# A change to a kernel

A Trainium2 kernel in Tile. Each change is traced through the code before it is run; then its result is given, and at the end why.

## The inputs

From the reference program:

~~~python
D_MODEL = 1024
BATCH = 1
SEQ = 512
DEPTH = 2
GRID_W = 64
CTX_LEN = 256
N_MIXERS = 4
MIX_CONV = 0
MIX_POOL = 1
MIX_MLA = 2
MIX_CHUNK = 3
BRANCH = D_MODEL
EPS = 1e-6
CONV_WIDTH = 31
POOL_WINDOWS = (2, 4, 8, 16)
POOL_GROUP = BRANCH // len(POOL_WINDOWS)
MLA_HEADS = D_MODEL // 128
MLA_NOPE = 128
MLA_ROPE = 64
MLA_V = 128
MLA_Q_RANK = 3 * D_MODEL // 8
MLA_KV_RANK = D_MODEL // 4
MLA_KVC = MLA_KV_RANK + MLA_ROPE
MLA_SCALE = (MLA_NOPE + MLA_ROPE) ** -0.5
ROPE_THETA = 10000.0
Q_BLOCK = 128
CHUNK = 128
CHUNK_GROUPS = 8
CHUNK_GC = BRANCH // CHUNK_GROUPS
DEPTH_2 = 1
SB_HEADS = 16
SB_HEAD_DIM = 64
SB_WIDTH = SB_HEADS * SB_HEAD_DIM
RET_HEADS = 4
RET_QK_DIM = 256
RET_V_DIM = 2 * RET_QK_DIM
RET_QK_WIDTH = RET_HEADS * RET_QK_DIM
RET_V_WIDTH = RET_HEADS * RET_V_DIM
N_BRANCH = 2
BLOCK = 128
D_FF = -(-8 * D_MODEL // (3 * 256)) * 256
ROPE_BASE = 10000.0
N_MOD = 6
IN_WIDTH = 3 * SB_WIDTH + 2 * RET_QK_WIDTH + 2 * RET_V_WIDTH + N_BRANCH * D_MODEL
def setup_inputs(seed=0):
    out = dict(first_inputs(seed))
    for name, value in second_inputs(seed + 1).items():
        if name != "x":
            out[name + "_2"] = value
    return out
def setup_inputs(seed=0):
    import zlib
    import numpy as np
    out = dict(_drawn_inputs(seed))
    spreads = {}
    factors = {'norm_g': 3.2,
     'b_mod': 5.792,
     'cv_db': 8.0,
     'cv_ln_g': 7.122,
     'cv_ln_b': 8.0,
     'pl_scale': 5.311,
     'g_norm1_2': 13.561,
     'b_branch_2': 62.926,
     'g_norm2_2': 13.07,
     'g_final_2': 8.145}
    for name, (base, spread) in spreads.items():
        noise = np.random.default_rng([zlib.crc32(name.encode()), seed]).standard_normal(out[name].shape)
        drawn = base * np.exp(spread * noise) if base else spread * noise
        out[name] = jnp.asarray(drawn.astype(out[name].dtype))
    for name, factor in factors.items():
        out[name] = (out[name] * factor).astype(out[name].dtype)
    return out
~~~

## The kernel

This version passes the check below.

~~~python
from contextlib import ExitStack
import numpy as np
import concourse.bass as bass
from concourse import mybir
from concourse._compat import with_exitstack
F32 = mybir.dt.float32
F32R = mybir.dt.float32r
AF = mybir.ActivationFunctionType
ALU = mybir.AluOpType
P = 128
T = 512
D = 1024
KC = D // P
DFF = 2816
NF = DFF // P
TAPS = 31
HALO = TAPS // 2
EPS = 1e-6
WINDOWS = (2, 4, 8, 16)
RET_HEADS = 4
BIG = -float(2.0 ** 100)
WIDE = T + 2 * 16
GB = 8
VEC = {}
_n = 0
for _name, _w in (
    ("norm_g0", 8), ("norm_g1", 8), ("b_mod0", 24), ("b_mod1", 24), ("dw", 8 * TAPS), ("db", 8), ("dwe", 256), ("dbe", 8),
    ("ln_g", 8), ("ln_b", 8), ("pl_scale", 8), ("b_ada", 48), ("g1", 8), ("g2", 8), ("gf", 8),
    ("b_br", 16),
):
    VEC[_name] = _n
    _n += _w
NVEC = _n
def of(name, pairs):
    return [(name, k, m) for k, m in pairs]
def blocks_m_major(ms, ks):
    return [(k, m) for m in ms for k in ks]
def blocks_k_major(ms, ks):
    return [(k, m) for k in ks for m in ms]
K8 = range(KC)
CV_FIRST = [0, 8, 1, 9, 2, 10]
CV_REST = [m for i in range(3, 8) for m in (i, 8 + i)] + list(range(16, 24))
TAIL = blocks_k_major(range(6), K8) + blocks_m_major((6, 7), K8)
GRP = [(k, 2 * g + m) for g in range(4) for m in range(2) for k in (2 * g, 2 * g + 1)]
SBQ, SBK, SBV, RQ, RK, RV, RG, BRS, BRR = 0, 8, 16, 24, 32, 40, 56, 72, 80
def wide(base, n=4):
    return [(k, base + i) for k in K8 for i in range(n)]
SB_ORDER = "q0 k0 q1 k1 v0 q2 k2 q3 k3 v1 q4 k4 q5 k5 v2 q6 k6 q7 k7 v3".split()
def in2(name, i):
    if name == "v":
        return wide(SBV + 2 * i, 2)
    if name in "qk":
        return blocks_m_major(((SBQ if name == "q" else SBK) + i,), K8)
    if name == "rqk":
        return blocks_m_major((RQ + 2 * i, RQ + 2 * i + 1, RK + 2 * i, RK + 2 * i + 1), K8)
    if name == "rv":
        return wide(RV + 4 * i)
    if name == "rg":
        return blocks_m_major(range(RG + 4 * i, RG + 4 * i + 4), K8)
    return blocks_m_major(range(BRS, BRS + 16), K8)
BLOCKS = of("cv_w_in", blocks_k_major(CV_FIRST, K8) + blocks_m_major(CV_REST, K8)) + of("cv_w_out", TAIL)
BLOCKS += of("pl_w_in", blocks_m_major(range(16), K8)) + of("pl_w_grp", GRP) + of("pl_w_out", TAIL)
for _w in SB_ORDER:
    BLOCKS += of("w_in_2", in2(_w[0], int(_w[1:])))
for _h in range(RET_HEADS):
    if _h == 0:
        BLOCKS += of("w_in_2", in2("rqk", 0) + in2("rg", 0) + in2("rv", 0))
        BLOCKS += of("w_proj_sb_2", blocks_m_major(K8, K8))
    else:
        BLOCKS += of("w_in_2", in2("rv", _h) + in2("rg", _h))
    BLOCKS += of("w_in_2", in2("rqk", _h + 1) if _h + 1 < RET_HEADS else in2("br", 0))
    BLOCKS += of("w_proj_ret_2", blocks_m_major(K8, range(4 * _h, 4 * _h + 4)))
BLOCKS += of("w_out_2", TAIL)
for _i in range(NF):
    BLOCKS += of("w_ffn_in_2", blocks_m_major((_i, NF + _i), K8))
BLOCKS += of("w_ffn_out_2", blocks_m_major(range(8), range(NF)))
LEAD = 2
@with_exitstack
def body(ctx: ExitStack, tc, ap, out):
    nc = tc.nc
    PS = bass.MemoryType.PSUM
    const = ctx.enter_context(tc.tile_pool(name="const", bufs=1))
    wst = ctx.enter_context(tc.tile_pool(name="wst", bufs=4))
    wsp = ctx.enter_context(tc.tile_pool(name="wsp", bufs=3))
    hp = ctx.enter_context(tc.tile_pool(name="hp", bufs=16))
    tiny = ctx.enter_context(tc.tile_pool(name="tiny", bufs=4))
    psm = ctx.enter_context(tc.tile_pool(name="psm", bufs=2, space=PS))
    psr = ctx.enter_context(tc.tile_pool(name="psr", bufs=2, space=PS))
    uid = [0]
    def nm(p):
        uid[0] += 1
        return f"{p}{uid[0]}"
    class Phase:
        def __init__(self, name, bufs):
            self.stack, self.name = ExitStack(), name
            self.pool = {}
            for t, n in bufs.items():
                kw = {"space": PS} if t in "zd" else {}
                self.pool[t] = self.stack.enter_context(tc.tile_pool(name=f"{name}_{t}", bufs=n, reuse_waits="tile", **kw))
        def close(self):
            self.stack.close()
    phase = [Phase("A", {"y": 5, "e": 9, "p": 3, "dg": 4, "v": 2, "c": 9, "a": 22, "g": 2, "z": 2, "d": 2})]
    def at(tag="a", dt=F32, n=T):
        return phase[0].pool[tag].tile([P, n], dt, tag=tag, name=nm(tag))
    def ht():
        return hp.tile([P, T], F32R, tag="h", name=nm("h"))
    def pm():
        return psm.tile([P, T], F32, tag="m", name=nm("m"))
    def pz():
        return at("z")
    def pr():
        return psr.tile([P, T], F32, tag="r", name=nm("r"))
    def f(x):
        return x.bitcast(F32)
    mm = nc.tensor.matmul
    V, A, G = nc.vector, nc.scalar, nc.gpsimd
    HALF = (slice(0, 64), slice(64, 128))
    vec = const.tile([P, NVEC], F32, name="vec")
    ident = const.tile([P, P], F32, name="ident")
    x = []
    with tc.high_priority(offset=10000):
        for k in range(KC):
            t = const.tile([P, T], F32, name=nm("x"))
            nc.sync.dma_start(out=t, in_=ap["xt"][k])
            x.append(t)
        nc.sync.dma_start(out=ident, in_=ap["cst"][:, 0:P])
        nc.sync.dma_start(out=vec, in_=ap["vec"])
    def vc(name, i, n=1):
        return vec[:, VEC[name] + i:VEC[name] + i + n]
    def silu_c(name):
        t = const.tile([P, D], F32, tag="cb", name=nm("cb"))
        nc.sync.dma_start(out=t, in_=ap[name].broadcast_to((P, D)))
        A.activation(out=t, in_=t, func=AF.Silu)
        return t
    with tc.high_priority(offset=10000):
        cb = [silu_c("c")]
    cst = at()
    nc.scalar.dma_start(out=cst, in_=ap["cst"])
    cstr = const.tile([P, 4 * P], F32R, name="cstr")
    V.tensor_copy(out=cstr, in_=cst)
    identr, tri, upper, mask = (cstr[:, i * P:(i + 1) * P] for i in range(4))
    ones1 = const.tile([P, 1], F32, name="ones1")
    V.memset(ones1, 1.0)
    avg = const.tile([P, P], F32, name="avg")
    V.memset(avg, 1.0 / P)
    halfn = const.tile([P, 4], F32, name="halfn")
    V.memset(halfn, -0.5)
    mod = const.tile([P, 96], F32, name="mod")
    b1 = const.tile([P, 32], F32, name="b1")
    V.tensor_scalar(out=b1[:, 0:8], in0=vc("b_mod0", 8, 8), scalar1=1.0, scalar2=None, op0=ALU.add)
    V.tensor_scalar(out=b1[:, 8:16], in0=vc("b_mod1", 8, 8), scalar1=1.0, scalar2=None, op0=ALU.add)
    V.tensor_scalar(out=b1[:, 16:24], in0=vc("b_ada", 8, 8), scalar1=1.0, scalar2=None, op0=ALU.add)
    V.tensor_scalar(out=b1[:, 24:32], in0=vc("b_ada", 32, 8), scalar1=1.0, scalar2=None, op0=ALU.add)
    def bias_of(j):
        if j < 24:
            return b1[:, j - 8:j - 7] if 8 <= j < 16 else vc("b_mod0", j)
        if j < 48:
            j -= 24
            return b1[:, j:j + 1] if 8 <= j < 16 else vc("b_mod1", j)
        j -= 48
        if 8 <= j < 16:
            return b1[:, j + 8:j + 9]
        if 32 <= j < 40:
            return b1[:, j - 8:j - 7]
        return vc("b_ada", j)
    done, pace = [0], [0]
    def gemv():
        i = done[0]
        if i >= 96:
            return
        done[0] += 1
        if i == 48:
            cb.append(silu_c("c_2"))
        j = MOD_ORDER[i]
        with tc.high_priority(offset=3000):
            t = at("g", F32, D) if "g" in phase[0].pool else wst.tile([P, D], F32, tag="w", name=nm("gw"))
            nc.sync.dma_start(out=t, in_=ap["wmod"][j])
        V.tensor_tensor_reduce(
            out=t, in0=t, in1=cb[-1], scale=1.0, scalar=bias_of(j),
            op0=ALU.mult, op1=ALU.add, accum_out=mod[:, j:j + 1])
    def need(n):
        while done[0] < n:
            gemv()
    at_block, loaded, groups = [0], [0], {}
    def group(g):
        while loaded[0] <= min(g + LEAD, len(BLOCKS) // GB - 1):
            n = loaded[0]
            loaded[0] += 1
            for _ in range(pace[0]):
                gemv()
            w = wst.tile([P, GB * P], F32, tag="w", name=nm("w"))
            with tc.high_priority(offset=3000):
                nc.sync.dma_start(out=w, in_=ap["weights"][n])
            hi = wsp.tile([P, GB * P], F32R, tag="hi", name=nm("whi"))
            lo = wsp.tile([P, GB * P], F32R, tag="lo", name=nm("wlo"))
            A.copy(out=hi, in_=w)
            V.tensor_sub(out=lo, in0=w, in1=f(hi))
            groups[n] = hi, lo
        return groups[g]
    def block(i, n=1):
        g, r = divmod(at_block[0] + i, GB)
        hi, lo = group(g)
        return hi[:, r * P:(r + n) * P], lo[:, r * P:(r + n) * P]
    def mm3(o, l, r, first, last):
        mm(o, l[0], r[0], start=first, stop=False)
        mm(o, l[0], r[1], start=False, stop=False)
        mm(o, l[1], r[0], start=False, stop=last)
    def cols(hl, a, b):
        return hl[0][:, a:b], hl[1][:, a:b]
    turn = [0]
    def acc():
        turn[0] += 1
        return pm() if turn[0] % 2 else pz()
    def lin(src, ms, kn, evac, halves=False, acc=acc):
        if not halves:
            for m in ms:
                o = acc()
                for k in range(kn):
                    mm3(o, block(0), src[k], k == 0, k == kn - 1)
                    at_block[0] += 1
                evac(m, o, 0, T)
            return
        for a in (0, T // 2):
            b = a + T // 2
            for i, m in enumerate(ms):
                o = acc()
                for k in range(kn):
                    mm3(o[:, a:b], block(i * kn + k), cols(src[k], a, b), k == 0, k == kn - 1)
                evac(m, o, a, b)
        at_block[0] += len(ms) * kn
    def lin_k(src, ms, kn, evac):
        os = [pm() if i < 2 else at("d") if i > 3 and "d" in phase[0].pool else pz() for i in range(len(ms))]
        for k in range(kn):
            s = src(k) if callable(src) else src[k]
            for i in range(len(ms)):
                mm3(os[i], block(0), s, k == 0, k == kn - 1)
                at_block[0] += 1
        for i, m in enumerate(ms):
            evac(m, os[i], 0, T)
    def split(src, scale=None, into=None, tag="a"):
        hi, lo = into or (at(tag, F32R), at(tag, F32R))
        if scale is None:
            A.copy(out=hi, in_=src)
            V.tensor_sub(out=lo, in0=src, in1=f(hi))
        else:
            A.mul(out=hi, in_=src, mul=scale)
            V.scalar_tensor_tensor(out=lo, in0=src, scalar=scale, in1=f(hi), op0=ALU.mult, op1=ALU.subtract)
        return hi, lo
    def split_in(t, a=0, b=T, into=None, eng=None, n=T, tag="a"):
        hi, lo = into or (at(tag, F32R, n), at(tag, F32R, n))
        V.tensor_copy(out=hi[:, a:b], in_=t[:, a:b])
        (eng or V).tensor_tensor(out=lo[:, a:b], in0=t[:, a:b], in1=f(hi[:, a:b]), op=ALU.subtract)
        return hi, lo
    class Stat:
        def __init__(self, eng):
            self.n, self.acc, self.eng = 0, None, eng
        def add(self, t):
            self.n += 1
            if self.n == 1:
                self.acc = t
                return
            n = self.acc
            self.eng.tensor_tensor(out=n, in0=self.acc, in1=t, op=ALU.add)
    def colsum(ps, c0, tiles, a, b):
        for j in range(a // P, b // P):
            for i, t in enumerate(tiles):
                mm(ps[:, c0 + j:c0 + j + 1], t[:, j * P:(j + 1) * P], ones1, start=i == 0, stop=i == len(tiles) - 1)
    def bcast(ps, r, a, b):
        for j in range(a // P, b // P):
            mm(ps[:, j * P:(j + 1) * P], r[:, j:j + 1].to_broadcast([P, P]), ident, start=True, stop=True)
    def rsqrt_mean(sq, n, a, b, rb, meanwhile=None):
        j0, j1 = a // P, b // P
        c = pr()
        colsum(c, 0, sq, a, b)
        v = tiny.tile([P, 4], F32, tag="v", name=nm("v"))
        V.tensor_scalar(out=v[:, j0:j1], in0=c[:, j0:j1], scalar1=1.0 / n, scalar2=EPS, op0=ALU.mult, op1=ALU.add)
        r = tiny.tile([P, 4], F32, tag="r", name=nm("r"))
        G.tensor_tensor(out=r[:, j0:j1], in0=v[:, j0:j1], in1=halfn[:, j0:j1], op=ALU.pow)
        if meanwhile:
            next(meanwhile)
        bcast(rb, r, a, b)
    class Norm:
        def __init__(self, gcol, shcol, tag, eng=G, n=5):
            self.g, self.sh, self.tag = gcol, shcol, tag
            self.sum, self.n = Stat(eng), n
            self.tail = {}
            self.h = {}
        def chunk(self, m, a, b):
            if m < self.n:
                t = at(self.tag)
                A.activation(out=t, in_=x[m], func=AF.Square)
                self.sum.add(t)
                return
            if m not in self.tail:
                self.tail[m] = at(self.tag)
            A.activation(out=self.tail[m][:, a:b], in_=x[m][:, a:b], func=AF.Square)
        def stat(self, a, b):
            self.rb = pr()
            rsqrt_mean([self.sum.acc, *self.tail.values()], D, a, b, self.rb)
        def finish(self, a, b):
            self.stat(a, b)
            for k in range(KC):
                self.make(k, a, b)
        def make(self, k, a, b, pool=False):
            if k not in self.h:
                self.h[k] = (ht(), ht())
            hi, lo = self.h[k]
            t = at(self.tag)[:, a:b]
            V.scalar_tensor_tensor(out=t, in0=x[k][:, a:b], scalar=self.g(k), in1=self.rb[:, a:b], op0=ALU.mult, op1=ALU.mult)
            A.activation(out=hi[:, a:b], in_=t, func=AF.Identity, bias=self.sh(k))
            if pool:
                A.activation(out=t, in_=t, func=AF.Identity, bias=self.sh(k))
                G.tensor_tensor(out=lo[:, a:b], in0=t, in1=f(hi[:, a:b]), op=ALU.subtract)
            else:
                V.scalar_tensor_tensor(out=lo[:, a:b], in0=t, scalar=self.sh(k), in1=f(hi[:, a:b]), op0=ALU.add, op1=ALU.subtract)
    geff = const.tile([P, 32], F32, name="geff")
    def make_geff(i, gname, sccol, k0=0, n=8):
        V.tensor_tensor(out=geff[:, 8 * i + k0:8 * i + k0 + n], in0=vc(gname, k0, n), in1=mod[:, sccol + k0:sccol + k0 + n], op=ALU.mult)
    n0 = Norm(lambda k: geff[:, k:k + 1], lambda k: mod[:, k:k + 1], "c")
    sq = []
    for k in range(KC):
        t = at("c")
        A.activation(out=t, in_=x[k], func=AF.Square)
        if k % 2:
            G.tensor_tensor(out=sq[-1], in0=sq[-1], in1=t, op=ALU.add)
        else:
            sq.append(t)
    n0.rb = pr()
    rsqrt_mean(sq, D, 0, T, n0.rb)
    dwr, dws = at("a", F32R, 256), at("a")
    A.copy(out=dwr, in_=vc("dwe", 0, 256))
    V.tensor_copy(out=dws[:, 0:256], in_=f(dwr))
    V.tensor_sub(out=dws[:, 256:512], in0=vc("dwe", 0, 256), in1=f(dwr))
    diag = const.tile([P, P // 2], F32, name="diag")
    V.tensor_tensor(out=diag, in0=ident[:, 0:P // 2], in1=ident[:, P // 2:P], op=ALU.add)
    def diagonals(i, g, n, eng):
        res = []
        for s in range(2):
            t = at("a" if i == ON_PE[0] else "dg", F32R)
            c = 256 * s + 64 * ON_PE.index(i) + 32 * g + 8 * n
            eng.tensor_tensor(
                out=t.rearrange("p (a b) -> p a b", a=8),
                in0=diag.unsqueeze(1).to_broadcast([P, 8, P // 2]),
                in1=dws[:, c:c + 8].unsqueeze(2).to_broadcast([P, 8, P // 2]), op=ALU.mult)
            res.append(t)
        return res
    early = []
    def h0(k):
        need(2 * k + 2)
        make_geff(0, "norm_g0", 8, k, 1)
        n0.make(k, 0, T, True)
        early.append(diagonals(ON_PE[0], k // 4, k % 4, G))
        return n0.h[k]
    WY = T + 2 * HALO
    H2 = T // 2
    WE = H2 + 16
    ytile, yc, cv = {}, {}, {}
    pending = {}
    sums = pr()
    summed = [0]
    shift = []
    def tap(i, j):
        c = VEC["dw"] + i * TAPS + j
        return vec[:, c:c + 1]
    def conv_vector(chunks):
        ys = [ytile.pop(i) for i in chunks]
        for i in chunks:
            cv[i] = at("d")
        for j in range(TAPS):
            for y, i in zip(ys, chunks):
                if j == 0:
                    V.tensor_scalar(out=cv[i], in0=y[:, 0:T], scalar1=tap(i, 0), scalar2=vc("db", i), op0=ALU.mult, op1=ALU.add)
                else:
                    V.scalar_tensor_tensor(out=cv[i], in0=y[:, j:j + T], scalar=tap(i, j), in1=cv[i], op0=ALU.mult, op1=ALU.add)
            yield
    def conv_pool(i):
        y, o = ytile.pop(i), at("v")
        A.activation(out=o, in_=y[:, 0:T], func=AF.Identity, scale=tap(i, 0), bias=vc("db", i))
        for j in range(1, TAPS):
            p = at("p")
            A.mul(out=p, in_=y[:, j:j + T], mul=tap(i, j))
            G.tensor_tensor(out=o, in0=o, in1=p, op=ALU.add)
            if j == TAPS - 1:
                cv[i] = o
            yield
    def conv_tensor(i):
        ys, o = ytile.pop(i), pz()
        for g in range(2):
            for n in range(4):
                dg = early.pop(0) if early else diagonals(i, g, n, G if i in DIAG_POOL else V)
                for j in range(4):
                    q = 15 - 4 * n - j
                    r = ys[g][0][:, q:q + H2], ys[g][1][:, q:q + H2]
                    mm3(o[:, g * H2:(g + 1) * H2], cols(dg, j * P, j * P + P), r, q == 15 and g == 0, q == 0 and g == 1)
                if g == 1 and n == 3:
                    cv[i] = o
                yield
    def conv_end(i, psum):
        v = cv.pop(i)
        if not shift:
            c = v
            if psum:
                c = at("c")
                A.copy(out=c, in_=v)
            m = pr()
            mm(m, avg, c, start=True, stop=True)
            s = at("a")
            A.copy(out=s, in_=m)
            shift.append(s)
        t = at("c")
        if i in ON_PE:
            for g in range(2):
                for p in range(2):
                    r = HALF[p]
                    V.scalar_tensor_tensor(
                        out=t[HALF[g], p:T:2], in0=v[r, g * H2:(g + 1) * H2], scalar=vc("dbe", 2 * ON_PE.index(i) + g)[r, :],
                        in1=shift[0][r, p:T:2], op0=ALU.add, op1=ALU.subtract)
        else:
            V.tensor_sub(out=t, in0=v, in1=shift[0])
        yc[i] = t
        q = at("c")
        A.activation(out=q, in_=t, func=AF.Square)
        for c, w in enumerate((t, q)):
            for j in range(4):
                mm(sums[:, 4 * c + j:4 * c + j + 1], w[:, j * P:(j + 1) * P], ones1, start=summed[0] == 0, stop=summed[0] >= 56, skip_group_check=True)
                summed[0] += 1
    def ev_in(m, o, a, b):
        if m < 8:
            pending[m] = o
            return
        if m < 16:
            i = m - 8
            s = at()
            A.activation(out=s, in_=o, func=AF.Sigmoid)
            v = pending.pop(i)
            if i in ON_PE:
                ytile[i] = []
                for g in range(2):
                    y = at("e", F32, WE)
                    V.memset(y[:, 0:8], 0.0)
                    V.memset(y[:, 7 + H2:WE], 0.0)
                    for p in range(2):
                        V.tensor_tensor(out=y[HALF[p], 7 + p:7 + p + H2], in0=v[HALF[g], p:T:2], in1=s[HALF[g], p:T:2], op=ALU.mult)
                    ytile[i].append(split_in(y, 0, WE, n=WE, tag="e"))
                return
            y = at("y", F32, WY)
            V.memset(y[:, 0:HALO], 0.0)
            V.memset(y[:, HALO + T:WY], 0.0)
            V.tensor_tensor(out=y[:, HALO:HALO + T], in0=v, in1=s, op=ALU.mult)
            ytile[i] = y
            return
        t = at()
        A.activation(out=t, in_=o, func=AF.Silu)
        pending[m] = t
    def chain(make, chunks):
        for i in chunks:
            yield from make(i)
    running = {"P": chain(conv_pool, ON_POOL), "E": chain(conv_tensor, ON_PE), "V": conv_vector(ON_DVE)}
    def advance(kind, n):
        for _ in range(n):
            next(running[kind], 0)
    with tc.manual_schedule(engines={mybir.EngineType.Activation, mybir.EngineType.Pool}):
        lin_k(h0, CV_FIRST, KC, ev_in)
        for act in PLAN:
            kind, i = act[0], int(act[1:])
            if kind == "l":
                lin(n0.h, (i,), KC, ev_in)
                advance("P", 4)
                advance("V", 2)
            elif kind == "s":
                for _ in range(i):
                    advance("E", 1)
                    advance("P", 1)
                advance("V", i // 2)
            elif kind in "PV":
                advance(kind, i)
            elif kind == "+":
                pace[0] = i
            else:
                conv_end(i, kind == "A")
    need(24)
    st = sums
    mean = tiny.tile([P, 4], F32, tag="v", name=nm("mean"))
    V.tensor_scalar(out=mean, in0=st[:, 0:4], scalar1=1.0 / D, scalar2=None, op0=ALU.mult)
    msq = tiny.tile([P, 4], F32, tag="v2", name=nm("msq"))
    V.tensor_tensor(out=msq, in0=mean, in1=mean, op=ALU.mult)
    var = tiny.tile([P, 4], F32, tag="v3", name=nm("var"))
    V.scalar_tensor_tensor(out=var, in0=st[:, 4:8], scalar=1.0 / D, in1=msq, op0=ALU.mult, op1=ALU.subtract)
    V.tensor_scalar(out=var, in0=var, scalar1=EPS, scalar2=None, op0=ALU.add)
    rl = tiny.tile([P, 4], F32, tag="r", name=nm("rl"))
    G.tensor_tensor(out=rl, in0=var, in1=halfn, op=ALU.pow)
    mr = tiny.tile([P, 4], F32, tag="r2", name=nm("mr"))
    V.scalar_tensor_tensor(out=mr, in0=mean, scalar=-1.0, in1=rl, op0=ALU.mult, op1=ALU.mult)
    rb, mb = pr(), pr()
    bcast(rb, rl, 0, T)
    bcast(mb, mr, 0, T)
    def z0(k):
        t = yc.pop(k)
        V.tensor_tensor(out=t, in0=t, in1=rb, op=ALU.mult)
        V.tensor_tensor(out=t, in0=t, in1=mb, op=ALU.add)
        A.activation(out=t, in_=t, func=AF.Silu, scale=vc("ln_g", k), bias=vc("ln_b", k))
        (V if k < 2 else G).tensor_tensor(out=t, in0=t, in1=pending.pop(16 + k), op=ALU.mult)
        return split_in(t)
    def residual(gate, norm):
        def ev(m, o, a, b):
            V.scalar_tensor_tensor(out=x[m][:, a:b], in0=o[:, a:b], scalar=gate(m), in1=x[m][:, a:b], op0=ALU.mult, op1=ALU.add)
            if norm is not None:
                norm.chunk(m, a, b)
                if m == 7:
                    norm.finish(a, b)
        return ev
    zs = [None] * KC
    def z0c(k):
        zs[k] = z0(k)
        return zs[k]
    pace[0] = 2
    n1 = Norm(lambda k: geff[:, 8 + k:9 + k], lambda k: mod[:, 24 + k:25 + k], "c")
    ev = residual(lambda m: mod[:, 16 + m:17 + m], n1)
    lin_k(z0c, range(6), KC, ev)
    need(40)
    make_geff(1, "norm_g1", 32)
    pace[0] = 1
    lin(zs, (6, 7), KC, ev, halves=True)
    cnt = []
    for i in range(4):
        t = at("v" if i < 2 else "p")
        nc.scalar.dma_start(out=t, in_=ap["cnt"][i])
        cnt.append(t)
    pooled, sg = {}, {}
    def pool_chunk(m, v):
        w = WINDOWS[m // 2]
        W = T + 16
        cur, n = v, 1
        while n < w:
            s = at("y", F32, W)
            G.tensor_tensor(out=s[:, 0:W - 2 * n + 1], in0=cur[:, 0:W - 2 * n + 1], in1=cur[:, n:W - n + 1], op=ALU.add)
            cur, n = s, 2 * n
        t = at("c")
        G.tensor_tensor(out=t, in0=cur[:, 8 - w // 2:8 - w // 2 + T], in1=cnt[m // 2], op=ALU.mult)
        V.tensor_sub(out=t, in0=t, in1=v[:, 8:8 + T])
        pooled[m] = split_in(t)
    vt = {}
    def ev_pl(m, o, a, b):
        if m < 8:
            if m not in vt:
                vt[m] = at("y", F32, T + 16)
                V.memset(vt[m][:, 0:8], 0.0)
                V.memset(vt[m][:, 8 + T:16 + T], 0.0)
            A.copy(out=vt[m][:, 8 + a:8 + b], in_=o[:, a:b])
            if b == T:
                pool_chunk(m, vt.pop(m))
        else:
            t = at()
            A.activation(out=t, in_=o, func=AF.Silu)
            sg[m - 8] = t
    lin(n1.h, (0, 1), KC, ev_pl, halves=True)
    lin(n1.h, range(2, 16), KC, ev_pl)
    need(64)
    make_geff(2, "g1", 56)
    z1 = [None] * KC
    def ev_g(m, o, a, b):
        t = at("c")
        V.scalar_tensor_tensor(out=t, in0=o, scalar=vc("pl_scale", m), in1=sg.pop(m), op0=ALU.mult, op1=ALU.mult)
        z1[m] = split_in(t)
    for g in range(4):
        lin([pooled[2 * g], pooled[2 * g + 1]], (2 * g, 2 * g + 1), 2, ev_g)
    n2 = Norm(lambda k: geff[:, 16 + k:17 + k], lambda k: mod[:, 48 + k:49 + k], "c")
    ev = residual(lambda m: mod[:, 40 + m:41 + m], n2)
    lin_k(z1, range(6), KC, ev)
    lin(z1, (6, 7), KC, ev, halves=True)
    phase[0].close()
    phase[0] = Phase("B", {"o": 8, "s": 22, "a": 24, "z": 4})
    h = n2.h
    BANKS = ([(0, 0, T)], [(1, 0, T - P), (3, T - P, P)], [(2, 0, 2 * P)])
    WHERE = {j: (n, off, w) for n, bank in enumerate(BANKS) for j, off, w in bank}
    q_, k_, v_, osb = {}, {}, {}, []
    def lin_in(m):
        o = pm()
        for k in range(KC):
            mm3(o, block(0), h[k], k == 0, k == KC - 1)
            at_block[0] += 1
            if k == KC // 2 - 1:
                yield
        return o
    def sb_lin(w):
        i = int(w[1:])
        if w[0] == "v":
            v_[i] = [at("a", F32R) for _ in range(4)]
            for j in range(4):
                o = pm()
                for k in range(KC):
                    wh, wl = block(2 * k, 2)
                    hh, hl = cols(h[k], j * P, j * P + P)
                    mm(o[:, 0:2 * P], hh, wh, start=k == 0, stop=False)
                    mm(o[:, 0:2 * P], hh, wl, start=False, stop=False)
                    mm(o[:, 0:2 * P], hl, wh, start=False, stop=k == KC - 1)
                t = v_[i][j].rearrange("p (h s d) -> p h s d", h=4, s=2)
                split(o[:, 0:2 * P].rearrange("p (h d) -> p h d", h=4), into=(t[:, :, 0, :], t[:, :, 1, :]))
                if j == 3:
                    at_block[0] += 2 * KC
                yield
            return
        o = yield from lin_in((SBQ if w[0] == "q" else SBK) + i)
        if w[0] == "q":
            q_[i] = sb_q(o)
        else:
            k_[i] = sb_k(o)
        yield
    def sb_q(o):
        res = []
        for a, b in (HALF, HALF[::-1]):
            t = at("a", F32R)
            A.mul(out=t[a], in_=o[a], mul=0.125)
            V.scalar_tensor_tensor(out=t[b], in0=o[a], scalar=0.125, in1=f(t[a]), op0=ALU.mult, op1=ALU.subtract)
            res.append(t)
        return res
    def sb_k(o):
        res, lo = [], at("a", F32R)
        for a, b in (HALF, HALF[::-1]):
            t = at("a", F32R)
            A.copy(out=t[a], in_=o[a])
            V.tensor_sub(out=lo[a], in0=o[a], in1=f(t[a]))
            V.tensor_copy(out=t[b], in_=f(t[a]))
            res.append(t)
        return res, lo
    def sb_scores(hd):
        i, r = hd // 2, HALF[hd % 2]
        q, kh, kl = q_[i][hd % 2], k_[i][0][hd % 2], k_[i][1]
        zs, sp = {}, {}
        for n in (1, 2, 0):
            bank = BANKS[n]
            z = pz() if n < 2 else pr()
            w = bank[-1][1] + bank[-1][2]
            for bi, (j, off, wj) in enumerate(bank):
                o = z[:, off:off + wj]
                mm(o, kh[:, j * P:j * P + P], q[:, j * P:T], start=bi == 0, stop=False, skip_group_check=True)
                mm(o, kl[r, j * P:j * P + P], q[r, j * P:T], start=False, stop=False, skip_group_check=True)
            if len(bank) == 2:
                m2 = z.rearrange("p (a b) -> p a b", a=4)[:, 0:4:3, :]
                mm(m2, identr, mask.unsqueeze(1).to_broadcast([P, 2, P]), start=False, stop=True, skip_group_check=True)
            else:
                mm(z[:, 0:P], identr, mask, start=False, stop=True, skip_group_check=True)
            zs[n] = z, w
        ts = {}
        for n, (z, w) in zs.items():
            t = at("s")
            V.tensor_scalar(out=t[:, 0:w], in0=z[:, 0:w], scalar1=40.0, scalar2=None, op0=ALU.min)
            A.activation(out=t[:, 0:w], in_=t[:, 0:w], func=AF.Exp)
            A.activation(out=t[:, 0:w], in_=t[:, 0:w], func=AF.Ln, bias=1.0)
            V.tensor_tensor(out=t[:, 0:w], in0=z[:, 0:w], in1=t[:, 0:w], op=ALU.max)
            ts[n] = t
            for j in {1: (), 2: (2, 1), 0: (0,)}[n]:
                (n1, o1, w1), (n2, o2, w2) = WHERE[j], WHERE[j + 1]
                t1 = ts[n1][:, o1 + P:o1 + w1]
                V.tensor_tensor(out=t1, in0=t1, in1=ts[n2][:, o2:o2 + w2], op=ALU.add)
            for n1 in {1: (), 2: (2, 1), 0: (0,)}[n]:
                sp[n1] = split_in(ts[n1], 0, zs[n1][1], eng=G, tag="s")
        return zs, sp
    def sb_weights(zs, sp):
        for part in range(2):
            for n, (z, w) in zs.items():
                mm(z[:, 0:w], tri, sp[n][part][:, 0:w], start=False, stop=True, skip_group_check=True)
            for j in (2, 1, 0):
                (n1, o1, w1), (n2, o2, w2) = WHERE[j], WHERE[j + 1]
                mm(zs[n1][0][:, o1 + P:o1 + w1], upper, sp[n2][part][:, o2:o2 + w2], start=False, stop=True, skip_group_check=True)
        aa = {}
        for n, (z, w) in zs.items():
            e = at("s")
            A.activation(out=e[:, 0:w], in_=z[:, 0:w], func=AF.Exp)
            aa[n] = split_in(e, 0, w, eng=G, tag="s")
        return aa
    def sb_out(hd, aa):
        i, r = hd // 2, HALF[hd % 2]
        o = pm()
        for j in range(4):
            n, off, w = WHERE[j]
            v = v_[i // 2][j][:, hd % 4 * P:hd % 4 * P + P]
            for p in range(2):
                mm(o[:, j * P:T], v, aa[n][p][:, off:off + w], start=j == 0 and p == 0, stop=j == 3 and p == 1)
        if hd % 2 == 0:
            osb.append(at("o"))
        t = osb[i][r, :]
        A.copy(out=t, in_=o[HALF[1 - hd % 2], :])
        V.tensor_tensor(out=t, in0=o[r, :], in1=t, op=ALU.add)
    rot = []
    def ret_qk(hd):
        if not rot:
            for i in range(2):
                rot.append(at("s"))
                nc.scalar.dma_start(out=rot[i], in_=ap["rot"][i])
        res = []
        for base in (RQ, RK):
            m = [at("s") for _ in range(4)]
            for c in range(2):
                o = yield from lin_in(base + 2 * hd + c)
                for i in range(2):
                    V.tensor_tensor(out=m[2 * i + c], in0=o, in1=rot[(i + c) % 2], op=ALU.mult)
                if c == 1:
                    G.tensor_tensor(out=m[0], in0=m[0], in1=m[1], op=ALU.subtract)
                    G.tensor_tensor(out=m[2], in0=m[2], in1=m[3], op=ALU.add)
                    res.append((split_in(m[0]), split_in(m[2])))
                yield
        ret_in[hd] = res
    ret_in = {}
    def fill_all():
        for w in SB_ORDER:
            yield from sb_lin(w)
        yield from ret_qk(0)
        for e in range(4):
            o = yield from lin_in(RG + e)
            gate0.append(at("s"))
            V.tensor_copy(out=gate0[-1], in_=o)
            yield
    gate0 = []
    fill = fill_all()
    def go(n):
        for _ in range(n):
            next(fill, 0)
    pace[0] = 0
    go(4)
    tc.keep_in_program_order(A.preload_act_table_set("natural_log_exp_and_others"))
    cur = [sb_scores(0), sb_scores(1)]
    go(8)
    last = None
    for hd in range(16):
        if last:
            sb_out(*last)
        last = hd, sb_weights(*cur.pop(0))
        go(1)
        if hd < 14:
            cur.append(sb_scores(hd + 2))
        go(2 if hd < 12 else 3 if hd < 15 else 1)
    sb_out(*last)
    go(99)
    pace[0] = 1
    def ret_gate(hd):
        sg = []
        def ev(m, o, a, b):
            t = at("s")
            A.activation(out=t, in_=o, func=AF.Silu)
            sg.append(t)
        lin(h, range(RG + 4 * hd, RG + 4 * hd + 4), KC, ev)
        return sg
    def lin_tok():
        os = [pm() if j < 2 else pz() for j in range(4)]
        for k in range(KC):
            wh, wl = block(0, 4)
            at_block[0] += 4
            for j, o in enumerate(os):
                hh, hl = cols(h[k], j * P, j * P + P)
                mm(o, hh, wh, start=k == 0, stop=False)
                mm(o, hh, wl, start=False, stop=False)
                mm(o, hl, wh, start=False, stop=k == KC - 1)
        return [split(o) for o in os]
    def ret_scores(hd, q, k_):
        dec = at("s")
        nc.scalar.dma_start(out=dec, in_=ap["dec"][hd])
        sc = {}
        for bank in BANKS:
            z = pz()
            n = bank[-1][1] + bank[-1][2]
            for bi, (j, off, w) in enumerate(bank):
                o = z[:, off:off + w]
                for c in range(2):
                    kl, ql = cols(k_[c], j * P, j * P + P), cols(q[c], j * P, T)
                    mm(o, kl[0], ql[0], start=bi == 0 and c == 0, stop=False, skip_group_check=True)
                    mm(o, kl[0], ql[1], start=False, stop=False, skip_group_check=True)
                    mm(o, kl[1], ql[0], start=False, stop=c == 1, skip_group_check=True)
            t = at("s")
            for j, off, w in bank:
                V.tensor_tensor(out=t[:, off:off + w], in0=z[:, off:off + w], in1=dec[:, 0:w], op=ALU.mult)
            s = split_in(t, 0, n, tag="s")
            for j, off, w in bank:
                sc[j] = cols(s, off, off + w)
        return sc
    def ret_out(sc, v, sg, meanwhile):
        sq = Stat(G)
        oo = []
        for e in range(4):
            o = pz()
            for j in range(4):
                vl = cols(v[j], e * P, e * P + P)
                mm(o[:, j * P:T], vl[0], sc[j][0], start=j == 0, stop=False)
                mm(o[:, j * P:T], vl[0], sc[j][1], start=False, stop=False)
                mm(o[:, j * P:T], vl[1], sc[j][0], start=False, stop=j == 3)
            oo.append(at("s"))
            V.tensor_copy(out=oo[e], in_=o)
            q2 = at("s")
            A.activation(out=q2, in_=o, func=AF.Square)
            sq.add(q2)
        rb = pr()
        next(meanwhile)
        rsqrt_mean([sq.acc], 512, 0, T, rb, meanwhile)
        for e in range(4):
            V.tensor_tensor(out=oo[e], in0=oo[e], in1=rb, op=ALU.mult)
            G.tensor_tensor(out=oo[e], in0=oo[e], in1=sg[e], op=ALU.mult)
        res = [split_in(t) for t in oo]
        for _ in meanwhile:
            pass
        return res
    def ev_sb(m, o, a, b):
        psb[m] = at()
        A.copy(out=psb[m], in_=o)
    def ev_ret(m, o, a, b):
        if m not in pret:
            pret[m] = at("o")
            A.copy(out=pret[m], in_=o)
        else:
            V.tensor_tensor(out=pret[m], in0=o, in1=pret[m], op=ALU.add)
    gret, merged = {}, [None] * KC
    def ev_br(m, o, a, b):
        t = at("s")
        A.activation(out=t, in_=o, func=AF.Sigmoid, bias=vc("b_br", m - BRS))
        if m < BRR:
            G.tensor_tensor(out=psb[m - BRS], in0=t, in1=psb[m - BRS], op=ALU.mult)
        else:
            gret[m - BRR] = t
    def ev_last(m, o, a, b):
        t = pret.pop(m)
        V.tensor_tensor(out=t, in0=o, in1=t, op=ALU.add)
        V.tensor_tensor(out=t, in0=t, in1=gret.pop(m), op=ALU.mult)
        V.tensor_tensor(out=t, in0=t, in1=psb.pop(m), op=ALU.add)
        merged[m] = split_in(t)
    def ret_branches():
        for m in range(BRS, BRS + 16):
            lin(h, (m,), KC, ev_br)
            yield
    def pairwise(steps):
        for i, _ in enumerate(steps):
            if i % 2:
                yield
    psb, pret = {}, {}
    for hd in range(RET_HEADS):
        q, k_ = ret_in.pop(hd)
        if hd == 0:
            osb = [split_in(osb[i], into=(at("o" if i else "s", F32R), at("s", F32R))) for i in range(KC)]
        v = lin_tok()
        sc = ret_scores(hd, q, k_)
        if hd == 0:
            lin(osb, range(8), KC, ev_sb)
            sg = gate0
            for t in sg:
                tc.keep_in_program_order(A.activation(out=t, in_=t, func=AF.Silu))
        else:
            sg = ret_gate(hd)
        res = ret_out(sc, v, sg, pairwise(ret_qk(hd + 1)) if hd < RET_HEADS - 1 else ret_branches())
        del sc, v, sg
        if hd < RET_HEADS - 1:
            lin(res, range(8), 4, ev_ret)
        else:
            lin(res, range(8), 4, ev_last)
    need(96)
    make_geff(3, "g2", 80)
    n3 = Norm(lambda k: geff[:, 24 + k:25 + k], lambda k: mod[:, 72 + k:73 + k], "s")
    ev = residual(lambda m: mod[:, 64 + m:65 + m], n3)
    lin_k(merged, range(6), KC, ev)
    lin(merged, (6, 7), KC, ev, halves=True)
    phase[0].close()
    phase[0] = Phase("C", {"c": 9, "a": 44, "z": 4})
    h = n3.h
    u2 = [None] * NF
    sil = {}
    def ev_f(m, o, a, b):
        if m < NF:
            if m not in sil:
                sil[m] = at("c")
            A.activation(out=sil[m][:, a:b], in_=o[:, a:b], func=AF.Silu)
            return
        i = m - NF
        t = sil[i]
        V.tensor_tensor(out=t[:, a:b], in0=o[:, a:b], in1=t[:, a:b], op=ALU.mult)
        u2[i] = split_in(t, a, b, u2[i])
    lin(h, (0, NF), KC, ev_f, halves=True)
    for i in range(1, NF):
        lin(h, (i, NF + i), KC, ev_f)
    fin = Norm(None, None, "c")
    def fin_finish(a, b):
        fin.stat(a, b)
        for k in range(KC):
            t = at("c")
            V.scalar_tensor_tensor(out=t[:, a:b], in0=x[k][:, a:b], scalar=vc("gf", k), in1=fin.rb[:, a:b], op0=ALU.mult, op1=ALU.mult)
            nc.sync.dma_start(out=out[k, :, a:b], in_=t[:, a:b])
    fin.finish = fin_finish
    ev = residual(lambda m: mod[:, 88 + m:89 + m], fin)
    lin(u2, range(7), NF, ev)
    lin(u2, (7,), NF, ev, halves=True)
    phase[0].close()
ON_DVE, ON_POOL, ON_PE, DIAG_POOL = (0, 2), (1, 3), (4, 5, 6, 7), (6,)
PLAN = (
    "P2 V1 l3 l11 l4 l12 l5 s2 l13 s2 l6 s2 l14 s2 C1 C4 l7 l15 l16 l17 l18 +1 s4 C3 A0 A2 l19 s4 C5 s4 l20 s4 C6 s4 s4 C7 "
    "l21 l22 l23"
).split()
MOD_ORDER = []
for _i in range(8):
    MOD_ORDER += [_i, 8 + _i]
MOD_ORDER += list(range(16, 96))
def columns(v):
    return np.ascontiguousarray(np.asarray(v, np.float32).reshape(-1, P).T)
def tables():
    i = np.arange(P)
    ident = np.eye(P)
    tri = -(i[:, None] >= i[None, :]).astype(np.float64)
    upper = -(i[:, None] < i[None, :]).astype(np.float64)
    mask = np.where(i[:, None] >= i[None, :], BIG, 0.0)
    cst = np.concatenate([ident, tri, upper, mask], 1).astype(np.float32)
    t = np.arange(T)
    cnt = np.stack([1.0 / (np.minimum(t + w // 2, T) - np.maximum(t - w // 2, 0)) for w in WINDOWS])
    cnt = np.ascontiguousarray(np.broadcast_to(cnt[:, None], (4, P, T))).astype(np.float32)
    gamma = 1.0 - 2.0 ** (-5.0 - np.arange(RET_HEADS))
    diff = t[None, :] - i[:, None]
    dec = np.stack([np.where(diff >= 0, g ** np.maximum(diff, 0), 0.0) / 16.0 for g in gamma]).astype(np.float32)
    inv = (np.float32(10000.0) ** (-np.arange(0, 256, 2, dtype=np.float32) / np.float32(256))).astype(np.float32)
    ang = (inv[:, None] * t[None, :].astype(np.float32)).astype(np.float64)
    rot = np.stack([np.cos(ang), np.sin(ang)]).astype(np.float32)
    return {"cst": cst, "cnt": cnt, "dec": dec, "rot": rot}
def taps_by_half(dw, db):
    w = np.zeros((2, P // 2, len(ON_PE), 2, 32), np.float32)
    for n, i in enumerate(ON_PE):
        t = np.ascontiguousarray(dw[:, i * P:(i + 1) * P].T).reshape(2, P // 2, TAPS).transpose(1, 0, 2)[:, :, ::-1]
        w[0, :, n, :, 1:32] = t
        w[1, :, n, :, 0:31] = t
    b = np.stack([db.reshape(8, 2, P // 2)[i] for i in ON_PE]).reshape(2 * len(ON_PE), P // 2).T
    return w.reshape(P, -1), np.concatenate([b, b], 0)
def arrays_of(i):
    i = {k: np.asarray(v) for k, v in i.items()}
    a = {}
    a["xt"] = np.ascontiguousarray(i["x"][0].T).reshape(KC, P, T)
    a["c"], a["c_2"] = i["c"].reshape(1, D), i["c_2"].reshape(1, D)
    wm = np.concatenate([i["w_mod"][0].T, i["w_mod"][1].T, i["w_ada_2"][0].T], 0).reshape(96, P, D)
    a["wmod"] = np.ascontiguousarray(wm)
    dw = i["cv_dw"][0]
    a["vec"] = np.concatenate([
        columns(i["norm_g"][0]), columns(i["norm_g"][1]), columns(i["b_mod"][0]), columns(i["b_mod"][1]),
        np.ascontiguousarray(dw.T.reshape(8, P, TAPS).transpose(1, 0, 2)).reshape(P, 8 * TAPS),
        columns(i["cv_db"][0]), *taps_by_half(dw, i["cv_db"][0]), columns(i["cv_ln_g"][0]), columns(i["cv_ln_b"][0]), columns(i["pl_scale"][0]),
        columns(i["b_ada_2"][0]), columns(i["g_norm1_2"][0]), columns(i["g_norm2_2"][0]), columns(i["g_final_2"]),
        columns(i["b_branch_2"][0]),
    ], 1)
    w = {n: i[n][0].reshape(i[n].shape[1] // P, P, -1, P) for n in dict.fromkeys(b[0] for b in BLOCKS) if n != "pl_w_grp"}
    g = i["pl_w_grp"][0].reshape(4, 2, P, 2, P)
    b = np.stack([g[m // 2, k % 2, :, m % 2, :] if n == "pl_w_grp" else w[n][k, :, m, :] for n, k, m in BLOCKS])
    a["weights"] = np.ascontiguousarray(b.reshape(-1, GB, P, P).transpose(0, 2, 1, 3)).reshape(-1, P, GB * P)
    a.update(tables())
    return a
def kernel(**inputs):
    import concourse.bacc as bacc
    import concourse.tile as tile
    from concourse.bass_utils import run_bass_kernel_spmd
    nc = bacc.Bacc("TRN2", target_bir_lowering=False, num_devices=1)
    arrays = arrays_of(inputs)
    ap = {n: nc.dram_tensor(f"in_{n}", a.shape, mybir.dt.from_np(a.dtype), kind="ExternalInput").ap() for n, a in arrays.items()}
    out = nc.dram_tensor("out_x", (KC, P, T), F32, kind="ExternalOutput").ap()
    with tile.TileContext(nc) as tc:
        body(tc, ap, out)
    r = run_bass_kernel_spmd(nc, [{f"in_{n}": a for n, a in arrays.items()}], core_ids=[0])
    got = np.asarray(r.results[0]["out_x"])
    return np.ascontiguousarray(got.reshape(D, T).T).reshape(1, T, D)
~~~

## The check

Each version is built for the chip and then run in the instruction-level simulator with its race detector on. The run must end, and the outputs must be finite and agree with the reference within bounds. A version can fail by a data race, a semaphore race, a deadlock, NaN or inf, wrong values, a read of memory that it has not written, or a refusal by the build. The simulator fills memory that was never written with NaN and refuses most reads of bytes that still belong to an earlier tile. Tile gives a tile its slot at its first write; tiles of one tag take their slots in the order in which the code first writes them, while other ready work may be reordered; a deadlock over slots is found when the kernel is built.

## Change 1, to the kernel above

~~~diff
--- before.py
+++ after.py
@@ -118,7 +118,7 @@
     vec = const.tile([P, NVEC], F32, name="vec")
     ident = const.tile([P, P], F32, name="ident")
     x = []
-    with tc.high_priority(offset=10000):
+    with tc.high_priority(offset=20000):
         for k in range(KC):
             t = const.tile([P, T], F32, name=nm("x"))
             nc.sync.dma_start(out=t, in_=ap["xt"][k])
@@ -181,9 +181,9 @@
     def need(n):
         while done[0] < n:
             gemv()
-    at_block, loaded, groups = [0], [0], {}
+    at_block, loaded, groups, lead = [0], [0], {}, [LEAD]
     def group(g):
-        while loaded[0] <= min(g + LEAD, len(BLOCKS) // GB - 1):
+        while loaded[0] <= min(g + lead[0], len(BLOCKS) // GB - 1):
             n = loaded[0]
             loaded[0] += 1
             for _ in range(pace[0]):
@@ -262,9 +262,10 @@
             n = self.acc
             self.eng.tensor_tensor(out=n, in0=self.acc, in1=t, op=ALU.add)
     def colsum(ps, c0, tiles, a, b):
-        for j in range(a // P, b // P):
-            for i, t in enumerate(tiles):
-                mm(ps[:, c0 + j:c0 + j + 1], t[:, j * P:(j + 1) * P], ones1, start=i == 0, stop=i == len(tiles) - 1)
+        for i, t in enumerate(tiles):
+            for j in range(a // P, b // P):
+                first = i == 0 and j == a // P
+                mm(ps[:, c0 + j:c0 + j + 1], t[:, j * P:(j + 1) * P], ones1, start=first, stop=i == len(tiles) - 1, skip_group_check=True)
     def bcast(ps, r, a, b):
         for j in range(a // P, b // P):
             mm(ps[:, j * P:(j + 1) * P], r[:, j:j + 1].to_broadcast([P, P]), ident, start=True, stop=True)
@@ -316,17 +317,6 @@
     geff = const.tile([P, 32], F32, name="geff")
     def make_geff(i, gname, sccol, k0=0, n=8):
         V.tensor_tensor(out=geff[:, 8 * i + k0:8 * i + k0 + n], in0=vc(gname, k0, n), in1=mod[:, sccol + k0:sccol + k0 + n], op=ALU.mult)
-    n0 = Norm(lambda k: geff[:, k:k + 1], lambda k: mod[:, k:k + 1], "c")
-    sq = []
-    for k in range(KC):
-        t = at("c")
-        A.activation(out=t, in_=x[k], func=AF.Square)
-        if k % 2:
-            G.tensor_tensor(out=sq[-1], in0=sq[-1], in1=t, op=ALU.add)
-        else:
-            sq.append(t)
-    n0.rb = pr()
-    rsqrt_mean(sq, D, 0, T, n0.rb)
     dwr, dws = at("a", F32R, 256), at("a")
     A.copy(out=dwr, in_=vc("dwe", 0, 256))
     V.tensor_copy(out=dws[:, 0:256], in_=f(dwr))
@@ -346,9 +336,10 @@
         return res
     early = []
     def h0(k):
-        need(2 * k + 2)
         make_geff(0, "norm_g0", 8, k, 1)
         n0.make(k, 0, T, True)
+        block(0)
+        need(min(2 * k + 4, 16))
         early.append(diagonals(ON_PE[0], k // 4, k % 4, G))
         return n0.h[k]
     WY = T + 2 * HALO
@@ -459,8 +450,22 @@
     def advance(kind, n):
         for _ in range(n):
             next(running[kind], 0)
-    with tc.manual_schedule(engines={mybir.EngineType.Activation, mybir.EngineType.Pool}):
+    lead[0] = 1
+    with tc.manual_schedule(engines=HAND):
+        n0 = Norm(lambda k: geff[:, k:k + 1], lambda k: mod[:, k:k + 1], "c")
+        sq = []
+        for k in range(KC):
+            t = at("c")
+            A.activation(out=t, in_=x[k], func=AF.Square)
+            if k in (1, 3, 5):
+                G.tensor_tensor(out=sq[-1], in0=sq[-1], in1=t, op=ALU.add)
+            else:
+                sq.append(t)
+        n0.rb = pr()
+        need(2)
+        rsqrt_mean(sq, D, 0, T, n0.rb)
         lin_k(h0, CV_FIRST, KC, ev_in)
+        lead[0] = LEAD
         for act in PLAN:
             kind, i = act[0], int(act[1:])
             if kind == "l":
@@ -885,6 +890,7 @@
     lin(u2, range(7), NF, ev)
     lin(u2, (7,), NF, ev, halves=True)
     phase[0].close()
+HAND = {getattr(mybir.EngineType, e) for e in ("Activation", "Pool", "DVE", "PE")}
 ON_DVE, ON_POOL, ON_PE, DIAG_POOL = (0, 2), (1, 3), (4, 5, 6, 7), (6,)
 PLAN = (
     "P2 V1 l3 l11 l4 l12 l5 s2 l13 s2 l6 s2 l14 s2 C1 C4 l7 l15 l16 l17 l18 +1 s4 C3 A0 A2 l19 s4 C5 s4 l20 s4 C6 s4 s4 C7 "
~~~

### Trace

1. The hunks, in order.
- Priority of the `x`, `ident`, `vec` loads goes from 10000 to 20000 on the sync queue.
- `group` prefetches `lead[0]` groups ahead instead of `LEAD`; tags "w" (`wst`, 4 slots), "hi" and "lo" (`wsp`, 3 slots each).
- `colsum` swaps its loops, sets `start` on one matmul only and adds `skip_group_check`; PSUM tag "r" (`psr`, 2 slots).
- The `n0` statistics block leaves its old place.
- `h0` drops the leading `need`, adds `block(0)` and `need(min(2 * k + 4, 16))`; touches `mod`, tag "g" (2 slots).
- `lead[0] = 1`; the `n0` block returns inside `manual_schedule`, after `sums = pr()`; `sq` grows to five tiles of tag "c" (9 slots); `need(2)`; `lead[0] = LEAD` after `lin_k`.
- `HAND` adds DVE and PE to the engines kept in program order.

2. Priority. Only DMA issue order changes. Each reader still depends on its own tile, so this closes at once.

3. `colsum`. For five tiles and j = 0..3: matmul (i=0, j=0) has `start=True`. The Trainium skill, "PSUM — Partial Sum Buffer", states that such a matmul clears the written-bits of the whole bank on the quadrants it writes, here all 128 partitions, and that groups on disjoint columns may share one first matmul. So (0,1), (0,2), (0,3) find clear bits and overwrite; (1..4, j) accumulate. For a half with a = 256, `first` holds at j = 2 and column 3 overwrites. `c = pr()` is a fresh bank per call, and no other group starts in it. The same page gives matmuls as completing in program order. The sums are right.

4. `sq`. k=0 appends, k=1 adds into it, likewise (2,3) and (4,5); k=6 and k=7 append. All eight squares are counted once, divisor `D`. Eight "c" tiles fit in 9 slots; the three added-in tiles free after the Pool adds, before `make` needs its first ones.

5. Are `mod` columns written before `h0` reads them? `MOD_ORDER` is 0, 8, 1, 9, ... and h0(k) reads `mod[:, 8+k]` in `make_geff` and `mod[:, k]` as `sh(k)`, so `done` must be at least 2k+2. k=0: `need(2)`. End of h0(0): `need(4)`, enough for k=1. End of h0(3): 10, enough for k=4. End of h0(6): min(16,16) = 16, enough for k=7. Every read follows its write on DVE.

6. `block(0)` and `lead`. In h0(k) `at_block` is 6k and is not advanced; the result is dropped. k=0: g=0, groups 0 and 1 load. k=1: block 6, g=0, nothing; block 8 then loads group 2 into the third "hi" slot. k=2: block 12, g=1; block 16 loads group 3, which needs group 0's slot, read last at block 7, earlier on PE. k=4: block 24, g=3, group 4 loads in h0 and waits on group 1, whose readers are blocks 8..15. After `lead[0] = LEAD`, block 48 (g=6, groups to 6 loaded) loads 7 and 8, reusing the slots of 4 and 5, both fully read earlier. Inside `manual_schedule`, loading g+2 needs g-1 free, and all its readers precede in program order, so the wait points backward.

7. The "r" slots after the move. Creation order is now `sums`, `n0.rb`, then `c` in `rsqrt_mean`. Does `sums` hold a slot and block `c`? The slot is given at the first write. First writes run: `c` (colsum), `n0.rb` (bcast), `m` in `conv_end` at "C1", then `sums` in the same call. `c` frees after the `V.tensor_scalar` into `v`; `rb` frees after make(7); `m` takes one slot and `sums` the other. Later `rb, mb`: `rb` takes `m`'s slot, `mb` waits for the `mean` and `var` reads of `sums`, which need nothing from `mb`. This is the same write order as before, and no cycle forms.

8. PE and DVE now in program order. With four engines following one program order, a cycle needs a first write whose slot is freed only by a later instruction. The tags "m", "z", "d" and "e" are counted in program order.
- "m" and "z" (2 each), "d" (2): `lin_k` takes m, m, z, z, d, d for 0, 8, 1, 9, 2, 10; each pair is consumed in `ev_in`. "V1" then writes `cv[0]`, `cv[2]` into both "d" slots, freed by ev_in(10). They stay to "A0 A2"; no other "d" tile occurs.
- `acc` alternates m, z. l3 m, l11 z, l4 m, l12 z, l5 m (pending). s2: `conv_tensor(4)` takes a z and holds it until C4. l13 z, l6 m (pending), l14 z, with one z slot left each time and its earlier tile already evacuated. After 8 E steps chunk 4 ends; C4 frees it. l7 m, l15 z, l16 m, l17 z, l18 m; s4 opens chunk 5 in z; l19 z; C5; s4 opens chunk 6; l20 m; C6; chunk 7; C7. At most two z and two m tiles are live.
- "e" (9): each PE chunk allocates 6 tiles, 4 stay. l12 leaves 4; l13 peaks at 4+2+1+2 = 9 at most, leaving 8. After 8 E steps both halves of chunk 4 have been read by PE before l14's `ev_in`, so 4 remain; l14 leaves 8. At l15 chunk 5 has not started, which would need 12.

9. Step 8's last count needs checking. E steps: s2 after l5 (2), after l13 (2), after l6 (2), after l14 (2). So l14 comes after 6 steps, not 8: half g=0 of chunk 4 is done (2 tiles free), g=1 is still held. Live at l14: 2 + 4 = 6; g=0 adds y, hi, lo = 9, y frees, 8 live; g=1 adds y = 9, then `hi` needs a tenth.

10. Who frees that tenth slot? Candidates are chunk 4's g=1 pair, read by the `mm3` of E steps 7 and 8, in the "s2" after l14. Chunk 4's diagonals come from `early` (8 entries, all made in h0), so those matmuls need nothing from DVE after l14. PE order is l14's matmuls, then E7, E8, which accumulate into a z bank already held. They run while DVE's `tensor_copy` into `hi` waits, and the slot frees. The wait points forward yet closes.

11. l15, chunk 7. Live "e": chunk 5 (4) and chunk 6 (4) = 8. `y = at("e")` takes the ninth. `split_in` then does `V.tensor_copy(out=hi...)`, a tenth. `y` cannot free before that copy reads it. Only chunk 5's matmuls can free a slot, and they sit in "s4" after l16, l17, l18. On PE in order: l16 needs an m slot and weight groups. `group` makes each `lo` with `V.tensor_sub`, and l16 loads a new group whose `tensor_sub` is placed on DVE after l15's `ev_in`. With lead 2, l16 and l17 use groups loaded earlier, but l18 reads the group loaded at l16. Also `diagonals(5, ...)` run on `V`, since `DIAG_POOL` is (6,), and are placed after the blocked copy. The passing version left DVE and PE free to run these first; `HAND` removes that freedom.

12. Weighing. The cycle: DVE's copy into chunk 7's `hi` waits for an "e" slot; the slot needs chunk 5's `mm3`; those need `dg` tiles written by later DVE instructions. The semantics of `manual_schedule` are not printed; the finding rests on it fixing program order for the listed engines. No earlier fault was found, and a slot cycle is found at build, so the forecast is a deadlock.

Verdict before the run: it deadlocks (chance of passing: 13 in 100).

### Result

The version deadlocked.

~~~text
DeadlockException: Deadlock detected!
Tile cb566_3031 (needed by I-3032, InstDMACopy from kernel.py::132) is waiting for a slot of tag 'cb' of pool 'const' (bufs=1); all of that tag's slots are held by cb9_126.
Tile g350_1977 (needed by I-1978, InstDMACopy from kernel.py::177) is waiting for a slot of tag 'g' of pool 'A_g' (bufs=2); all of that tag's slots are held by g290_1538, g315_1718.
Tile v494_2678 (needed by I-2679, InstDMACopy from kernel.py::532) is waiting for a slot of tag 'v' of pool 'A_v' (bufs=2); all of that tag's slots are held by v196_1001, v493_2676.
Tile w316_1721 (needed by I-1722, InstDMACopy from kernel.py::193) is waiting for a slot of tag 'w' of pool 'wst' (bufs=4); all of that tag's slots are held by w250_1296, w259_1345, w268_1394, w291_1541.
Tile e240_1266 (needed by I-1268, InstTensorCopy from kernel.py::251) is waiting for a slot of tag 'e' of pool 'A_e' (bufs=9); all of that tag's slots are held by e181_909, e182_910, e184_918, e185_919, e209_1089, e210_1090, e212_1098, e213_1099, e239_1261.
If the tiles on a line above must be live at the same time, raise bufs= for their tag or give some of them another tag.
  line 959, in kernel: with tile.TileContext(nc) as tc:
~~~

## Trying a fix

Steps 11 and 12 found it: `e240_1266`, chunk 7's first `hi`, waits on DVE while `e181` to `e185` (chunk 5), `e209` to `e213` (chunk 6) and its own `y`, `e239_1261`, hold all nine slots. `HAND`'s DVE entry set it off; chunk 5's eight steps must precede "l15".

~~~diff
--- before.py
+++ after.py
@@ -894,5 +894,5 @@
 ON_DVE, ON_POOL, ON_PE, DIAG_POOL = (0, 2), (1, 3), (4, 5, 6, 7), (6,)
 PLAN = (
-    "P2 V1 l3 l11 l4 l12 l5 s2 l13 s2 l6 s2 l14 s2 C1 C4 l7 l15 l16 l17 l18 +1 s4 C3 A0 A2 l19 s4 C5 s4 l20 s4 C6 s4 s4 C7 "
+    "P2 V1 l3 l11 l4 l12 l5 s2 l13 s2 l6 s2 l14 s2 C1 C4 l7 s4 s4 l15 l16 l17 l18 +1 C3 A0 A2 l19 C5 s4 l20 s4 C6 s4 s4 C7 "
     "l21 l22 l23"
 ).split()
~~~

Chunk 5's eight steps now precede l15, so only chunk 6's four "e" tiles remain and chunk 7 peaks at 4+2+3 = 9. The order of the l entries, and so of the weight blocks, stays. Before C3 and A0 the Pool chain gets 70 steps of 60 needed, the Vector one 35 of 31. Chunk 5 holds one "z" bank until C5, leaving one for l15, l17 and l19. No pool grows. A later slot cycle that this one hid remains the main risk. Chance of passing: 83 in 100.

The patched version passed the check.

The pass confirms that the moved steps remove this cycle; it was not run on a chip. "chunk 5's eight steps must precede" is too strong: 13 "e" slots would also cover chunk 7's peak, if SBUF has room for them. The patch cures the fault and keeps `HAND`. It gives up running those steps behind l15 to l18. At l14 an "e" wait on later steps still stands; it did not stop the build, and moving the "s2" after l14 ahead of it would remove it.

## Why change 1 failed

The deciding rule: an engine kept in program order must not wait for a slot whose last reader needs that engine's own later work. It follows from the unprinted behaviour of `manual_schedule`, which both runs bear out. The count of nine "e" slots was the same in the passing kernel, but only Activation and Pool were listed there, so DVE and PE could run chunk 5 first. The message's DMA lines are likely waits behind the stalled DVE.

On a chip. The build stops while the instructions are being ordered, so no program exists and nothing reaches a chip.

The trace in hindsight. Steps 11 and 12 decided it and hold. Step 8's "After 8 E steps both halves of chunk 4 have been read by PE before l14's `ev_in`" is false: 6 steps precede l14, as step 9 corrected. Its "which would need 12" for l15 is one short: 12 tiles remain after l15, but the peak is 13, while the second half's `y` is still live. The order of a listed engine was an assumption in step 12; the failure and the pass of the patched version both fit it. The build got past l14, so step 10's forward wait did close. The patched version keeps the new `colsum` and `need` counts, which supports steps 3 and 5 in the simulator.

To carry over. When a change adds engines to a manual schedule, recount in program order the peak of live tiles for every pool tag those engines write, and for each allocation beyond `bufs` check whether the releasing reader depends on a later instruction of the blocked engine.
